# A change to a kernel

A Trainium2 kernel in raw Bass. Each change is traced through the code before it is run; then its result is given, and at the end why.

## The inputs

From the reference program:

~~~python
D_MODEL = 1024
BATCH = 1
SEQ = 512
DEPTH = 1
DEC_BATCH = 8
DEC_SEQ = 8
PAST_LEN = 4096
PAGE_SIZE = 128
MIX_WIDTH = D_MODEL
SGU_WIDTH = MIX_WIDTH // 2
CONV_WIDTH = MIX_WIDTH - SGU_WIDTH
SGU_HEADS = 4
SGU_HEAD_DIM = SGU_WIDTH // SGU_HEADS
CHUNK = 128
CONV_K = 31
MEM_TOKENS = 256
X_HEADS = 4
X_HEAD_DIM = D_MODEL // X_HEADS
FFN_DIM = 4 * D_MODEL
IN_COLS = 2 * SGU_WIDTH + 2 * CONV_WIDTH
EPS = 1e-6
kernel_name = 'hymba_sgu_conformer_macaron_decoder_step'
_drawn_inputs = setup_inputs
def setup_inputs(seed: int = 0) -> dict:
    key = jax.random.key(seed)
    ks = iter(jax.random.split(key, 48))
    def nrm(shape, scale):
        return jax.random.normal(next(ks), shape, jnp.float32) * scale
    def gain(shape):
        return 1.0 + nrm(shape, 0.02)
    L = DEPTH
    d = D_MODEL
    return {
        'x_prompt': nrm((BATCH, SEQ, d), 1.0),
        'x_sample': nrm((DEC_BATCH, DEC_SEQ, d), 1.0),
        'mem_prompt': nrm((BATCH, MEM_TOKENS, d), 1.0),
        'cache_mem_k': nrm((L, DEC_BATCH, MEM_TOKENS, X_HEADS, X_HEAD_DIM), 1.0),
        'cache_mem_v': nrm((L, DEC_BATCH, MEM_TOKENS, X_HEADS, X_HEAD_DIM), 1.0),
        'state_conv': nrm((L, DEC_BATCH, CONV_K - 1, CONV_WIDTH), 0.5),
        'ffn1_g_pre': gain((L, d)),
        'ffn1_w_gate': nrm((L, d, FFN_DIM), d ** -0.5),
        'ffn1_w_up': nrm((L, d, FFN_DIM), d ** -0.5),
        'ffn1_w_down': nrm((L, FFN_DIM, d), FFN_DIM ** -0.5),
        'ffn1_g_post': gain((L, d)),
        'mix_g_pre': gain((L, d)),
        'mix_w_in': nrm((L, d, IN_COLS), d ** -0.5),
        'sgu_ln_g': gain((L, SGU_WIDTH)),
        'sgu_ln_b': nrm((L, SGU_WIDTH), 0.02),
        'sgu_w_s': nrm((L, SGU_HEADS, CHUNK, CHUNK), CHUNK ** -0.5),
        'sgu_b_s': 1.0 + nrm((L, SGU_HEADS, CHUNK), 0.02),
        'conv_w': nrm((L, CONV_K, CONV_WIDTH), CONV_K ** -0.5),
        'conv_b': nrm((L, CONV_WIDTH), 0.02),
        'conv_ln_g': gain((L, CONV_WIDTH)),
        'conv_ln_b': nrm((L, CONV_WIDTH), 0.02),
        'mix_w_out': nrm((L, MIX_WIDTH, d), MIX_WIDTH ** -0.5),
        'mix_g_post': gain((L, d)),
        'mem_g': gain((L, d)),
        'xattn_g_pre': gain((L, d)),
        'xattn_w_q': nrm((L, d, X_HEADS * X_HEAD_DIM), d ** -0.5),
        'xattn_w_k': nrm((L, d, X_HEADS * X_HEAD_DIM), d ** -0.5),
        'xattn_w_v': nrm((L, d, X_HEADS * X_HEAD_DIM), d ** -0.5),
        'xattn_w_o': nrm((L, X_HEADS * X_HEAD_DIM, d), (X_HEADS * X_HEAD_DIM) ** -0.5),
        'xattn_g_post': gain((L, d)),
        'ffn2_g_pre': gain((L, d)),
        'ffn2_w_gate': nrm((L, d, FFN_DIM), d ** -0.5),
        'ffn2_w_up': nrm((L, d, FFN_DIM), d ** -0.5),
        'ffn2_w_down': nrm((L, FFN_DIM, d), FFN_DIM ** -0.5),
        'ffn2_g_post': gain((L, d)),
    }
def setup_inputs(seed=0):
    import zlib
    import numpy as np
    out = dict(_drawn_inputs(seed))
    spreads = {}
    factors = {'ffn1_g_pre': 3.885,
     'ffn1_g_post': 5.909,
     'sgu_ln_g': 8.091,
     'sgu_ln_b': 8.57,
     'sgu_b_s': 4.702,
     'conv_b': 4.197,
     'conv_ln_g': 7.084,
     'conv_ln_b': 8.0,
     'mix_g_post': 4.064,
     'mem_g': 2.911,
     'xattn_g_pre': 4.992,
     'xattn_g_post': 18.973,
     'ffn2_g_pre': 28.985,
     'ffn2_g_post': 47.087}
    for name, (base, spread) in spreads.items():
        noise = np.random.default_rng([zlib.crc32(name.encode()), seed]).standard_normal(out[name].shape)
        drawn = base * np.exp(spread * noise) if base else spread * noise
        out[name] = __import__('jax').numpy.asarray(drawn.astype(out[name].dtype))
    for name, factor in factors.items():
        out[name] = (out[name] * factor).astype(out[name].dtype)
    return out
~~~

## The kernel

This version passes the check below. Parts that the changes do not touch are left out, as marked.

~~~python
from contextlib import ExitStack
import concourse.bass as bass
from concourse import mybir
F32 = mybir.dt.float32
F32R = mybir.dt.float32r
ACT = mybir.ActivationFunctionType
ALU = mybir.AluOpType
AX_X = mybir.AxisListType.X
ds = bass.ds
PARTS = 2
PDT = F32R
PRODUCTS = [(0, 0), (0, 1), (1, 0)]
P = 128
D = 1024
KT = D // P
FFN = 4096
SEQ = 512
NB = 8
DEC = 8
T = SEQ + NB * DEC
HALF = T // 2
FOLD = T // 4
BLOCKS = FFN // D
MEM = 256
MT = MEM // P
HEADS = 4
SGW = 512
CW = 512
CT = CW // P
TAPS = 31
LEFT = TAPS - 1
GLU_S = LEFT + SEQ
GLU_W = GLU_S + NB * (LEFT + DEC)
EPS = 1e-6
TT = 5
JOBS_PER_BLOCK = 3 * KT
SLABS_PER_BLOCK = JOBS_PER_BLOCK // 2
GROUPS = 8
KH = KT // 2
RAW = 2
P1, P5, P6, P2, P7, P4, P3 = range(7)
def token_tile(i):
    return i * P, (P if i < 4 else NB * DEC)
class Plan:
# ... lines 45 to 48 left out
        self.base = {}
    def job_run(self, name, count):
        self.base[name] = (self.jobs, self.n)
        self.jobs += count
        self.n += count
# ... lines 54 to 57 left out
def make_plan():
    pl = Plan()
# ... lines 60 to 70 left out
    pl.job_run("k2", 2)
    pl.job_run("sv2", 1)
    pl.use("vt1")
    pl.job_run("sv3", 1)
    pl.use("vt2")
    pl.job_run("u0", 1)
    pl.use("vt3")
    pl.job_run("u1", 1)
# ... lines 79 to 87 stand in the diff
    pl.job_run("q", 8)
    for i in range(4):
        pl.use(f"sc{i}")
        for b in (2 * i, 2 * i + 1):
# ... lines 92 to 102 left out
def build(nc, a, out):
    pl = make_plan()
# ... lines 105 to 113 left out
    with ctx:
# ... lines 115 to 131 left out
        def sem(name):
            return ctx.enter_context(nc.semaphore(name))
# ... lines 134 to 137 left out
        convw = sb("convw", [P, CT, TAPS + 1])
# ... lines 139 to 148 left out
        bst, bag = small[:, 40:70], small[:, 70:80]
        vrs, rc = small[:, 80:85], small[:, 85:90]
        h = sb("h", [P, KT, T])
        raw = sb("raw", [P, RAW, KT, 256])
        rr = views("region_r", [("R", [P, T], F32), ("acc", [P, T], F32)], [("part", [P, 4, HALF], F32)])
        rw = views("region_w", [("wp", [P, 2, PARTS, KT, P], PDT), ("kT", [P, KT, MEM], F32), ("vtok", [P, MT, D], F32)],
                   [("wu", [P, 7, PARTS, KH, P], PDT), ("q13", [P, 2, KH, P], F32)],
                   [("wp_", [P, 2, PARTS, KT, P], PDT), ("b12", [P, PARTS, KH, HALF], PDT)])
        R, acc, part = (rr[k] for k in ("R", "acc", "part"))
        wp, kT, vtok, wu, q13, b12 = (rw[k] for k in ("wp", "kT", "vtok", "wu", "q13", "b12"))
        above = PARTS * KT * T
        ra = views("region_a", [("nb", [P, 7, PARTS, KH, HALF], PDT)], [("n", [P, PARTS, KT, T], PDT)],
                   [("pT", [P, 8, SEQ], F32), ("kts", [P, 2, KT, MEM], F32)],
                   [("pT_", [P, 8, SEQ], F32), ("vx", [P, 2, MT, D], F32)],
                   [("vT", [P, KT, MEM], F32), ("ktok", [P, MT, D], F32)],
                   [("a0", [P, above], F32), ("xin", [P, TT, D], F32)],
                   [("a1", [P, above], F32), ("sv", [P, TT, SGW], F32), ("glu", [P, CT, GLU_W], F32)],
                   [("a2", [P, above], F32), ("memraw", [P, MT, D], F32)],
                   [("a3", [P, above], F32), ("kring", [P, 3, MT, D], F32)],
# ... lines 168 to 175 stand in the diff
        rt = views("region_t", [("sq", [P, 2, T], F32), ("sil", [P, 2, T], F32)],
                   [("psm", [P, 2, MEM], F32), ("os", [P, 2, MEM], F32)])
# ... lines 178 to 183 stand in the diff
        slots = [ctx.enter_context(nc.psum_tensor(f"slot{i}", [P, 2, 512], F32)) for i in range(4)]
        HI0 = {"ffn1": 0, "mix": KT * BLOCKS, "att": KT * BLOCKS + 8, "ffn2": KT * BLOCKS + 8 + KT + 1}
        MID0 = {"ffn1": 0, "mix": KT * BLOCKS, "ffn2": KT * BLOCKS + 8}
        GATE0 = {"ffn1": 0, "glu0": 2, "glu1": 4, "ffn2": 6}
# ... lines 188 to 193 left out
        t1, t2, k1, k2 = slice(0, HALF), slice(HALF, T), slice(KH, KT), slice(0, KH)
# ... lines 195 to 200 left out
        convb, clg, clb = ([gvec[:, CV0 + 4 * i + t:CV0 + 4 * i + t + 1] for t in range(CT)] for i in range(3))
        slot_free = [sem(f"slot_free{i}") for i in range(4)]
        job_done = sem("job_done")
        filled = sem("filled")
        loaded = [sem(f"loaded{i}") for i in range(RAW)]
        whi, wlo = sem("whi"), sem("wlo")
        ld_small, ld_cw, ld_ws, ld_bs, ld_ln, ld_st = (sem(f"ld_{x}") for x in ("small", "cw", "ws", "bs", "ln", "st"))
        ld_rest = sem("ld_rest")
        ld_mem, ld_xs, ld_bd = sem("ld_mem"), sem("ld_xs"), sem("ld_bd")
        ld_x = [sem(f"ld_x{i}") for i in range(4)]
        ld_k = [sem(f"ld_k{i}") for i in range(4)]
        ld_v = [sem(f"ld_v{i}") for i in range(5)]
        id_set, const_set, masked, bd_zero, glu_zero, eps_set = (
            sem(x) for x in ("id_set", "const_set", "masked", "bd_zero", "glu_zero", "eps_set"))
        mem_sq, mem_rt, mem_rs, mem_n = (sem(x) for x in ("mem_sq", "mem_rt", "mem_rs", "mem_n"))
        gate_out, gate_scaled, k_stored, v_stored = (sem(x) for x in ("gate_out", "gate_scaled", "k_stored", "v_stored"))
        normed, turned_b, b_hi, b_lo = sem("normed"), sem("turned_b"), sem("b_hi"), sem("b_lo")
        a11_hi, q13_hi, q2_hi, a2_hi, q4_hi = (sem(x) for x in ("a11_hi", "q13_hi", "q2_hi", "a2_hi", "q4_hi"))
        a11_lo, q13_lo, q2_lo, a2_lo, q4_lo = (sem(x) for x in ("a11_lo", "q13_lo", "q2_lo", "a2_lo", "q4_lo"))
        q13_sum, q2_sum, q4_sum = (sem(x) for x in ("q13_sum", "q2_sum", "q4_sum"))
        p1_done, p5_done, p6_done, p2_done, p7_done, p4_done = (sem(f"p{i}_done") for i in (1, 5, 6, 2, 7, 4))
        p1_copied, p6_copied, p7_copied, c22_done = (sem(x) for x in ("p1_copied", "p6_copied", "p7_copied", "c22_done"))
        c21_silu, c11_silu, c22_silu = (sem(x) for x in ("c21_silu", "c11_silu", "c22_silu"))
        c21_mul, c11_mul, c22_mul = (sem(x) for x in ("c21_mul", "c11_mul", "c22_mul"))
        gated, mid_hi, mid_ready = sem("gated"), sem("mid_hi"), sem("mid_ready")
        sums = {}
        for s, parts in (("pre", ("squared", "recip", "added", "summed", "hi", "ready")),
                         ("post", ("squared", "recip", "added", "scaled", "done"))):
            made = {x: sem(f"{s}_{x}") for x in parts}
            for i in range(1, 5):
                sums[f"{s}{i}"] = made
        sums["cmean"] = {"summed": sem("cmean_summed")}
        sums["cvar"] = {x: sem(f"cvar_{x}") for x in ("squared", "recip", "summed")}
        NORMS = ("pre1", "post1", "pre2", "cvar", "post2", "pre3", "post3", "pre4", "post4")
        rooted, spread = sem("rooted"), sem("spread")
        PER_NORM = {"squared": KT, "recip": 1, "summed": 3, "hi": KT, "ready": KT, "scaled": KT, "done": KT}
        def normed_to(s, x, count):
            if s[0] != "p":
                return sums[s][x], count
            each = (4 if s.startswith("pre") else KT - 2) if x == "added" else PER_NORM[x]
            return sums[s][x], (int(s[-1]) - 1) * each + count
# ... lines 242 to 247 stand in the diff
            sem(x) for x in ("qs_zero", "qs_ready", "ps_zero", "s_exp", "os_ready"))
        vs_used, gs_ready = sem("vs_used"), sem("gs_ready")
        stored, y_stored = sem("stored"), sem("y_stored")
        y_turned, y_out_a, y_out_v = (sem(x) for x in ("y_turned", "y_out_a", "y_out_v"))
# ... lines 252 to 272 left out
        def wait_use_freed(eng, u):
            eng.wait_ge(slot_free[u % 4], u // 4 + 1)
        def wait_freed(eng, name):
            wait_use_freed(eng, pl.aux[name][1])
# ... lines 277 to 280 left out
        VECTORS = ([(8 * k, 8, a[name].rearrange("l (t p) -> (l t) p", p=P)) for k, name in enumerate(GAINS)]
                   + [(CV0 + 4 * k, 4, a[name].rearrange("l (t p) -> (l t) p", p=P))
                      for k, name in enumerate(("conv_b", "conv_ln_g", "conv_ln_b"))])
# ... lines 284 to 287 left out
                   + [("xattn_w_v", c * 256) for c in range(4)]
                   + [("mix_w_out", c * 256) for c in range(4)]
                   + [("xattn_w_q", c * 256) for c in range(4)] + [("xattn_w_o", c * 256) for c in range(4)])
# ... lines 291 to 297 stand in the diff
        WINOGRAD = [pl.base[name][0] + b * JOBS_PER_BLOCK + i for name in ("ffn1", "ffn2") for b in range(BLOCKS)
                    for i in range(0 if b else GROUPS, 2 * GROUPS)]
        def prepared(J):
            return J - sum(j < J for j in KV) - sum(j < J for j in WINOGRAD)
# ... lines 302 to 313 left out
        def group_use(name, g):
            return pl.base[name][1] + 2 * g
        def group_count(name, g, b):
# ... lines 317 to 322 stand in the diff
            return raw[:, s % RAW, k2, 0:P]
        def a2_of(s):
            return raw[:, s % RAW, k2, :].rearrange("p k (c n) -> p c k n", c=2)
        def a21_twice(s):
            return raw[:, s % RAW, k1, P:2 * P].unsqueeze(1).to_broadcast([P, 2, KH, P])
# ... lines 328 to 331 left out
        def _(sp):
# ... lines 333 to 379 left out
            sp.dma_start(xin[0:NB * DEC, 4], x_s).then_inc(ld_xs, 16)
# ... lines 381 to 395 left out
            sp.dma_start(y_sample.rearrange("b s d -> (b s) d"), ytok[0:NB * DEC, 4]).then_inc(y_stored, 16)
# ... lines 397 to 401 left out
        def _(pool):
# ... lines 403 to 420 left out
            for b in range(NB):
                o = slice(b * DEC, (b + 1) * DEC)
                pool.dma_start(bd[o, :, o], wsT[0:DEC, :, 0:DEC]).then_inc(ld_bd, 16)
            def ffn(name):
                def add_weights(g, b):
# ... lines 426 to 428 left out
                    nc.gpsimd.tensor_tensor(a11_of(s), a11_of(s), q13[:, 0], ALU.add).then_inc(q2_sum, 1)
                    pool.wait_ge(q2_lo, group_count(name, g, b))
                    nc.gpsimd.tensor_tensor(a11_of(s), a12_of(s), a11_of(s), ALU.add).then_inc(q4_sum, 1)
# ... lines 432 to 438 left out
            nc.gpsimd.memset(glu[:, :, 0:LEFT], 0.0).then_inc(glu_zero, 1)
            pool.wait_ge(job_done, pl.base["glu0"][0])
            pool.dma_start(straw[:, :, :], a["state_conv"].rearrange("l (g b) k c -> (b k) (l g) c", g=2)).then_inc(ld_st, 16)
            pool.dma_start(lng[:, :], a["sgu_ln_g"].partition_broadcast(P).rearrange("p l c -> p (l c)")).then_inc(ld_ln, 16)
            pool.dma_start(lnb[:, :], a["sgu_ln_b"].partition_broadcast(P).rearrange("p l c -> p (l c)")).then_inc(ld_ln, 16)
            pool.dma_start(cs_s[0, :, 0:LEFT - DEC, :], a["state_conv"][0, :, DEC:LEFT, :]).then_inc(stored, 16)
            pool.wait_ge(ld_ln, 32)
            for i in range(TT):
                m = token_tile(i)[1]
                pool.wait_ge(sv_n, i + 1)
                nc.gpsimd.tensor_tensor(sv[0:m, i], sv[0:m, i], lng[0:m, :], ALU.mult).then_inc(sv_g, 1)
                pool.wait_ge(sv_g, i + 1)
                nc.gpsimd.tensor_tensor(sv[0:m, i], sv[0:m, i], lnb[0:m, :], ALU.add).then_inc(sv_b, 1)
            pool.wait_ge(sv_b, TT)
            pool.dma_start(cv_p[0, 0, :, :], sv[:, 3]).then_inc(stored, 16)
            pool.dma_start(cv_s.rearrange("l b s c -> (l b s) c"), sv[0:NB * DEC, 4]).then_inc(stored, 16)
            for name, dst, rows, done in (("ktok", mem_k_o, ktok, k_stored), ("vtok", mem_v_o, vtok, v_stored)):
                for t in range(MT):
                    wait_freed(pool, f"{name}{t}")
                pool.dma_start(dst.rearrange("l b (t p) h d -> p (l b t) (h d)", p=P), rows[:, :, :]).then_inc(done, 16)
# ... lines 459 to 461 left out
            pool.dma_start(cs_s[0, :, LEFT - DEC:LEFT, :], osm[0:NB * DEC, :]).then_inc(stored, 16)
            pool.wait_ge(stored, 16 * 5)
            for b in range(NB):
# ... lines 465 to 470 left out
                dst = kring[:, b % 4] if b % 4 < 3 else k3[:, :, :]
                pool.dma_start(dst, ck[b].rearrange("(t p) d -> p t d", p=P)).then_inc(ld_k[b % 4], 16)
                if b == 3:
                    nc.gpsimd.memset(qs[:, :, :, :], 0.0).then_inc(qs_zero, 1)
            for b in range(NB):
# ... lines 476 to 483 left out
                dst = vx[:, b - 3] if 3 <= b < 5 else kring[:, b % 5]
                pool.dma_start(dst, cv[b].rearrange("(t p) d -> p t d", p=P)).then_inc(ld_v[b % 5], 16)
            ffn("ffn2")
        @block.scalar
        def _(act):
            def prepare(J, b=0, products=None):
# ... lines 490 to 497 left out
                elif J >= 2:
                    act.wait_ge(job_done, two_before(J) + 1 + b * JOBS_PER_BLOCK)
                nc.scalar.activation(wp[:, J % 2, 0], raw[:, s % RAW, :, (J % 2) * P:(J % 2 + 1) * P], ACT.Copy)\
                    .then_inc(whi, 1)
            def copy_job(name, i, dst, cols=None):
# ... lines 503 to 509 stand in the diff
                free(nc.scalar.activation(dst if cols else halves(dst), src, ACT.Copy), u)
            def square(name, t, src):
                if t >= 2:
# ... lines 513 to 530 left out
            def pre_norm(post, pre, g, job, kind="plain", dst=n):
                for t in range(KT):
                    if post:
                        act.wait_ge(*normed_to(post, "done", t + 1))
                    elif t in (0, 3):
                        prepare(t // 3)
                    nc.scalar.activation(dst[:, 0, t], h[:, t], ACT.Copy, scale=gain[g][t]).then_inc(sums[pre]["hi"], 1)
# ... lines 538 to 549 left out
            def ffn(name, post, beside=None):
                J0, u0 = pl.base[name]
                def b_high(dst, src):
                    nc.scalar.activation(dst, src, ACT.Copy).then_inc(b_hi, 1)
                def high(tile, src):
                    nc.scalar.activation(mid[:, 0, tile], src, ACT.Copy).then_inc(mid_hi, 1)
# ... lines 556 to 583 left out
                def high_a11(g, b):
                    nc.scalar.activation(wu[:, P1, 0], a11_of(slab_in(g, b)), ACT.Copy).then_inc(a11_hi, 1)
                def high_q13(g, b):
                    act.wait_ge(q13_sum, group_count(name, g, b))
                    nc.scalar.activation(wu[:, P5:P7 + 1:P7 - P5, 0], q13[:, :, :, :], ACT.Copy).then_inc(q13_hi, 1)
                def high_q2(g, b):
                    act.wait_ge(q2_sum, group_count(name, g, b))
                    nc.scalar.activation(wu[:, P6, 0], a11_of(group_slab(name, g)), ACT.Copy).then_inc(q2_hi, 1)
                def high_a2(g, b):
                    nc.scalar.activation(wu[:, P2:P4 + 1:P4 - P2, 0], a2_of(group_slab(name, g)), ACT.Copy).then_inc(a2_hi, 1)
                def high_q4(g, b):
                    act.wait_ge(q4_sum, group_count(name, g, b))
                    nc.scalar.activation(wu[:, P3, 0], a11_of(group_slab(name, g)), ACT.Copy).then_inc(q4_hi, 1)
                def copy_p1(g, b):
                    act.wait_ge(p1_done, group_count(name, g, b))
                    nc.scalar.activation(part1, slot(group_use(name, g))[:, 0, 0:HALF], ACT.Copy).then_inc(p1_copied, 1)
                def copy_p6(g, b):
                    act.wait_ge(p6_done, group_count(name, g, b))
                    nc.scalar.activation(part6[g % 2], slot(group_use(name, g))[:, 0, 0:HALF], ACT.Copy).then_inc(p6_copied, 1)
                def copy_p7(g, b):
                    act.wait_ge(p7_done, group_count(name, g, b))
                    nc.scalar.activation(part7, slot(group_use(name, g))[:, 0, 0:HALF], ACT.Copy).then_inc(p7_copied, 1)
# ... lines 606 to 615 left out
                def silu_rest(g, b):
# ... lines 617 to 619 left out
                    nc.scalar.activation(gate_c[:, 1, t2], gate_c[:, 1, t2], ACT.Silu, scale=-1.0).then_inc(c22_silu, 1)
# ... lines 621 to 641 left out
                def groups(g0, b):
                    for g in range(g0, GROUPS):
                        last, after_up = g == GROUPS - 1, g % 2 == 0 and g > g0
# ... lines 645 to 719 left out
            wait_aux(act, "convw")
# ... lines 721 to 724 left out
            def memory_roots():
# ... lines 726 to 731 left out
                nc.scalar.activation(mss, mss, ACT.Sqrt, scale=1.0 / D, bias=epst[:, 0:1]).then_inc(mem_rt, 1)
            ffn("ffn1", "post1", memory_roots)
            for t in range(MT):
                wait_aux(act, f"mem{t}")
                for kt in range(KT):
                    ins = nc.scalar.activation(memT[:, kt, t * P:(t + 1) * P], eight(aux(f"mem{t}"))[:, kt, :], ACT.Copy,
                                               scale=gain["mem_g"][kt])
# ... lines 739 to 743 left out
            for r in range(2):
                wait_aux(act, f"state{r}")
                if r == 0:
                    act.wait_ge(glu_zero, 1)
                for ct in range(CT):
                    dst = glu[:, ct, GLU_S + 38 * 4 * r:GLU_S + 38 * 4 * (r + 1)].rearrange("p (b k) -> p b k", b=4)[:, :, 0:LEFT]
# ... lines 750 to 758 stand in the diff
            free_aux(nc.scalar.activation(rc[0:NB * DEC, 4:5], aux("rcol")[0:NB * DEC, 1, 0:1], ACT.Copy), "rcol")
            def v_turned(t):
                wait_aux(act, f"vt{t}")
                if t == 0:
                    wait_freed(act, "rcol")
                for i in range(TT):
                    m = token_tile(i)[1]
                    ins = nc.scalar.activation(sv[0:m, i, t * P:(t + 1) * P], flat(aux(f"vt{t}"))[0:m, i * P:(i + 1) * P],
                                               ACT.Copy, scale=rc[0:m, i:i + 1])
                free_aux(ins, f"vt{t}")
            for t in range(2):
                copy_job("k0", t, kT[:, t], MEM)
            for t in range(4):
                if t >= 2:
                    wait_aux(act, f"vt{t - 2}")
                copy_job(f"sv{t}", 0, sq[:, t % 2])
                if t:
                    v_turned(t - 1)
# ... lines 777 to 782 stand in the diff
            for e in range(2, 4):
                wait_use_freed(act, pl.base["glu1"][1] + e)
            for ct in range(CT):
                src = glu[:, ct, GLU_S:GLU_W].rearrange("p (b k) -> p b k", b=NB)[:, :, LEFT:LEFT + DEC]
                ins = nc.scalar.activation(gsm[:, ct].rearrange("p (b k) -> p b k", b=NB), src, ACT.Copy)
            ins.then_inc(gs_ready, 1)
            copy_job("k4", 0, kT[:, 4], MEM)
            act.wait_ge(sv_mv, TT)
            nc.scalar.activation(vrs[:, 0:4], bag[:, 1:8:2], ACT.Sqrt, bias=epst[:, 0:1])
# ... lines 792 to 798 stand in the diff
                    act.wait_ge(cc_ready, t + 1)
                else:
                    wait_freed(act, "cmean")
                if t >= 2:
                    act.wait_ge(*normed_to("cvar", "summed", t - 1))
                nc.scalar.activation(sq[:, t % 2], f[:, 4 + t], ACT.Square).then_inc(sums["cvar"]["squared"], 1)
            for t in range(4):
                if t == 1:
                    root("cvar", CW)
                act.wait_ge(gated, t + 1)
# ... lines 809 to 821 stand in the diff
                    free_aux(nc.scalar.activation(rows[:, t], flat(aux(f"{name}{t}")), ACT.Copy), f"{name}{t}")
            rows_turned("ktok", ktok)
            def project(job, post):
                for t in range(KT):
# ... lines 826 to 828 left out
                    square(post, t, slot(u)[:, :, 0:HALF])
# ... lines 830 to 843 left out
            for t in range(KT):
# ... lines 845 to 847 left out
                nc.scalar.activation(qs[:, t].rearrange("p g (b c) -> p g b c", b=4)[:, :, :, 0:DEC],
                                     f[:, t, SEQ:T].rearrange("p (g b k) -> p g b k", g=2, b=4), ACT.Copy).then_inc(qs_ready, 1)
# ... lines 850 to 892 left out
            nc.scalar.activation(os_[:, 0], aux("pvs")[:, 0, 0:MEM], ACT.Copy).then_inc(os_ready, 1)
# ... lines 894 to 907 left out
            nc.scalar.activation(ytok[0:NB * DEC, 4], flat(aux("y4"))[0:NB * DEC, :], ACT.Copy).then_inc(y_out_a, 1)
        @block.vector
        def _(dve):
            V = nc.vector
            def prepare(J, b=0):
# ... lines 913 to 918 left out
                V.tensor_tensor(wp[:, J % 2, 1], raw[:, s % RAW, :, (J % 2) * P:(J % 2 + 1) * P],
                                wp[:, J % 2, 0].bitcast(F32), ALU.subtract).then_inc(wlo, 1)
# ... lines 921 to 928 left out
            def reciprocal(name):
                dve.wait_ge(rooted, NORMS.index(name) + 1)
                V.reciprocal(folded[:, :], folded[:, :]).then_inc(sums[name]["recip"], 1)
                if name != "cvar":
                    wait_freed(dve, name)
            def low_part(pre, g, t, dst=n):
                dve.wait_ge(*normed_to(pre, "hi", t + 1))
                V.scalar_tensor_tensor(out=dst[:, 1, t], in0=h[:, t], scalar=gain[g][t], in1=dst[:, 0, t].bitcast(F32),
                                       op0=ALU.mult, op1=ALU.subtract).then_inc(sums[pre]["ready"], 1)
                if t % 2:
# ... lines 939 to 941 left out
                    V.tensor_tensor(acc[:, :], sq[:, 0], sq[:, 1], ALU.add).then_inc(sums[pre]["added"], 1)
            def post_norm(post, g, pre=None, gpre=None, dst=n):
                reciprocal(post)
                for t in range(KT + 2):
                    if t < KT:
                        V.scalar_tensor_tensor(out=f[:, t], in0=f[:, t], scalar=gain[g][t], in1=R[:, :],
                                               op0=ALU.mult, op1=ALU.mult).then_inc(sums[post]["scaled"], 1)
                    if 1 <= t <= KT:
                        dve.wait_ge(*normed_to(post, "scaled", t))
                        V.tensor_tensor(h[:, t - 1], h[:, t - 1], f[:, t - 1], ALU.add).then_inc(sums[post]["done"], 1)
# ... lines 952 to 959 left out
            def scale_gate(name, e):
                dve.wait_ge(gate_out, GATE0[name] + e + 1)
                V.tensor_tensor(sil[:, e], sil[:, e], R[:, :], ALU.mult).then_inc(gate_scaled, 1)
            def ffn(name, post, g_pre, beside=None):
                J0, u0 = pl.base[name]
                def b_low(k, dst, src):
                    dve.wait_ge(b_hi, 8 * STAGE[name] + k + 1)
                    V.tensor_tensor(dst[:, 1], src, dst[:, 0].bitcast(F32), ALU.subtract).then_inc(b_lo, 1)
                def low(tile, src):
                    dve.wait_ge(mid_hi, HI0[name] + tile + 1)
                    V.tensor_tensor(mid[:, 1, tile], src, mid[:, 0, tile].bitcast(F32), ALU.subtract).then_inc(mid_ready, 1)
# ... lines 971 to 973 left out
                def first_pair():
# ... lines 975 to 977 left out
                    for t in range(KT):
                        V.scalar_tensor_tensor(out=f[:, t], in0=h[:, t], scalar=gain[g_pre][t], in1=R[:, :],
                                               op0=ALU.mult, op1=ALU.mult).then_inc(normed, 1)
# ... lines 981 to 997 left out
                def second_pair():
                    base = 4 * STAGE[name]
                    dve.wait_ge(b_lo, 8 * STAGE[name] + 4)
                    V.tensor_tensor(B11, B11, B12, ALU.subtract).then_inc(turned_b, 1)
# ... lines 1002 to 1030 left out
                def low_q13(g, b):
                    dve.wait_ge(q13_hi, group_count(name, g, b))
                    V.tensor_tensor(wu[:, P5:P7 + 1:P7 - P5, 1], q13[:, :, :, :], wu[:, P5:P7 + 1:P7 - P5, 0].bitcast(F32),
                                    ALU.subtract).then_inc(q13_lo, 1)
# ... lines 1035 to 1038 left out
                def low_a2(g, b):
                    dve.wait_ge(a2_hi, group_count(name, g, b))
                    V.tensor_tensor(wu[:, P2:P4 + 1:P4 - P2, 1], a2_of(group_slab(name, g)),
                                    wu[:, P2:P4 + 1:P4 - P2, 0].bitcast(F32), ALU.subtract).then_inc(a2_lo, 1)
# ... lines 1043 to 1063 left out
                def multiply_c21(g, b):
                    dve.wait_ge(c21_silu, pair_count(name, g, b))
                    dve.wait_ge(p4_done, group_count(name, g, b))
                    V.scalar_tensor_tensor(out=up_c[:, 1, t1], in0=slot(group_use(name, g))[:, 0, 0:HALF], scalar=-1.0,
                                           in1=gate_c[:, 1, t1], op0=ALU.mult, op1=ALU.mult).then_inc(c21_mul, 1)
                def multiply_first(g, b):
# ... lines 1070 to 1072 left out
                    V.tensor_tensor(up_c[:, 0], up_c[:, 0], gate_c[:, 0], ALU.mult).then_inc(c11_mul, 1)
                def multiply_c22(g, b):
# ... lines 1075 to 1077 left out
                    V.scalar_tensor_tensor(out=up_c[:, 1, t2], in0=up_c[:, 1, t2], scalar=-1.0, in1=gate_c[:, 1, t2],
                                           op0=ALU.mult, op1=ALU.mult).then_inc(c22_mul, 1)
# ... lines 1080 to 1095 left out
                def groups(g0, b):
                    for g in range(g0, GROUPS):
                        last, after_up = g == GROUPS - 1, g % 2 == 0 and g > g0
# ... lines 1099 to 1163 left out
                last = BLOCKS - 1
# ... lines 1165 to 1183 left out
            def memory_rows():
                dve.wait_ge(mem_rt, 1)
                V.reciprocal(mss, mss).then_inc(mem_rs, 1)
                dve.wait_ge(mem_rs, 1)
                for t in range(MT):
                    V.tensor_scalar(memraw[:, t], memraw[:, t], mss[:, t:t + 1], None, ALU.mult).then_inc(mem_n, 1)
# ... lines 1190 to 1192 left out
            def glu_gate(g, e):
                J, u = pl.base[f"glu{g}"]
                take_scaled(sil[:, e], J + e, u + e)
                if g or e:
                    prepare(J + e + 2)
            def glu_value(g, e):
                J, u = pl.base[f"glu{g}"]
                ct = 2 * g + e
                src = slot(u + 2 + e)
                dve.wait_ge(gate_scaled, GATE0[f"glu{g}"] + e + 1)
                dve.wait_ge(job_done, J + 2 + e + 1)
                V.tensor_tensor(glu[:, ct, LEFT:LEFT + HALF], src[:, 0, 0:HALF], sil[:, e, 0:HALF], ALU.mult)
                rest = SEQ - HALF
                V.tensor_tensor(glu[:, ct, LEFT + HALF:LEFT + SEQ], src[:, 1, 0:rest], sil[:, e, HALF:SEQ], ALU.mult)
                dst = glu[:, ct, GLU_S:GLU_W].rearrange("p (b k) -> p b k", b=NB)[:, :, LEFT:LEFT + DEC]
                free(V.tensor_tensor(dst, src[:, 1, rest:HALF].rearrange("p (b k) -> p b k", b=NB),
                                     sil[:, e, SEQ:T].rearrange("p (b k) -> p b k", b=NB), ALU.mult), u + 2 + e)
                prepare(two_behind(J + 2 + e))
# ... lines 1211 to 1233 stand in the diff
                def step():
                    J, u = pl.base[f"u{t}"]
                    take_scaled(f[:, t], J, u)
                    if t < 2:
                        prepare(J + 2)
                return step
            for e in range(2):
                glu_gate(0, e)
            scale_gates(0)
            for e in range(2):
                glu_value(0, e)
# ... lines 1245 to 1272 stand in the diff
                                             in1=halves(f[:, 4 + t]), op0=ALU.mult, op1=ALU.add)
                if t < CT - 1:
                    ins.then_inc(cc_ready, 1)
                else:
                    free_aux(ins, "cmean")
            def gated_low(t):
                dve.wait_ge(mid_hi, HI0["mix"] + t + 1)
                V.tensor_tensor(mid[:, 1, t], sil[:, t % 2], mid[:, 0, t].bitcast(F32), ALU.subtract).then_inc(mid_ready, 1)
            dve.wait_ge(ld_bs, 16)
            for t in range(4):
# ... lines 1283 to 1292 left out
                V.tensor_tensor(s, s, f[:, t], ALU.mult).then_inc(gated, 1)
# ... lines 1294 to 1299 left out
            for t in range(CT):
                V.tensor_tensor(f[:, 4 + t], f[:, 4 + t], R[:, :], ALU.mult).then_inc(cn_ready, 1)
# ... lines 1302 to 1330 left out
            def scale_rows(i):
                c = slice(4 * i, 4 * i + 4)
                wait_freed(dve, f"sc{i}")
                V.reciprocal(sm[:, c], sm[:, c]).then_inc(rs_ready, 1)
# ... lines 1335 to 1338 left out
            for i in range(4):
                wait_aux(dve, f"sc{i}")
                V.tensor_reduce(mx[:, 4 * i:4 * i + 4], flat(aux(f"sc{i}")).rearrange("p (h m) -> p h m", h=HEADS),
                                AX_X, ALU.max, negate=True).then_inc(mx_ready, 1)
# ... lines 1343 to 1353 left out
            for r in range(2):
                V.tensor_reduce(smx[:, r:r + 1], psm[:, r], AX_X, ALU.max, negate=True).then_inc(smx_ready, 1)
            for r in range(2):
                dve.wait_ge(s_exp, r + 1)
                V.reciprocal(ssm[:, r:r + 1], ssm[:, r:r + 1]).then_inc(srs_ready, 1)
                dve.wait_ge(srs_ready, r + 1)
                V.tensor_scalar(psm[:, r], psm[:, r], ssm[:, r:r + 1], None, ALU.mult).then_inc(sp_ready, 1)
# ... lines 1361 to 1379 left out
        def _(pe):
# ... lines 1381 to 1398 left out
            def memory_jobs(name, count):
                for i in range(count):
                    J, u = pl.base[name][0] + i, pl.base[name][1] + i
                    s = J // 2
                    wait_slot(pe, u)
                    pe.wait_ge(loaded[s % RAW], 16 * (s // RAW + 1))
                    for kt in range(KT):
                        ins = pe.matmul(slot(u)[:, 0, 0:MEM], raw[:, s % RAW, kt, (J % 2) * P:(J % 2 + 1) * P], memT[:, kt, :],
                                        start=kt == 0, stop=kt == KT - 1)
                    ins.then_inc(job_done, 1)
# ... lines 1409 to 1470 left out
            def ffn(name, pre):
# ... lines 1472 to 1519 left out
                def block_of(g0, b):
# ... lines 1521 to 1539 left out
                    first = start_job(name, 16, b)
# ... lines 1541 to 1591 left out
            def turn_v(t):
                wait_use_freed(pe, pl.base[f"sv{t}"][1])
# ... lines 1594 to 1609 left out
            def spatial(heads):
                pe.wait_ge(sv_b, TT)
                pe.wait_ge(masked, 1)
                pe.wait_ge(ld_bd, 16 * NB)
                for hd in heads:
                    name, cols = f"sg{hd}", slice(hd * P, (hd + 1) * P)
                    wait_slot(pe, pl.aux[name][1])
                    for c in range(4):
# ... lines 1618 to 1626 stand in the diff
                pe.wait_ge(*normed_to("cvar", "squared", t + 1))
# ... lines 1628 to 1634 stand in the diff
            turn_rows("ktok", kT)
# ... lines 1636 to 1643 stand in the diff
            turn("glup", [(aux("glup")[0:LEFT, 0, ct * P:(ct + 1) * P], glu[:, ct, SEQ:SEQ + LEFT]) for ct in range(CT)])
            pe.wait_ge(gs_ready, 1)
            turn("glus", [(aux("glus")[0:NB * DEC, 0, ct * P:(ct + 1) * P], gsm[:, ct, :]) for ct in range(CT)])
            jobs_normed("q", "pre3", KT)
# ... lines 1648 to 1700 left out
            for b in range(NB):
# ... lines 1702 to 1708 left out
                ins.then_inc(vs_used if b < NB - 1 else filled, 1)
# ... lines 1710 to 1723 left out
            for kt in range(KT):
                pe.wait_ge(*normed_to("post4", "done", kt + 1))
# ... lines 1726 to 1757 left out
~~~

## The check

Each version is built for the chip and then run in the instruction-level simulator with its race detector on. The run must end, and the outputs must be finite and agree with the reference within bounds. A version can fail by a data race, a semaphore race, a deadlock, NaN or inf, wrong values, a read of memory that it has not written, or a refusal by the build. The simulator fills memory that was never written with NaN and refuses most reads of bytes that still belong to an earlier tile.

## Change 1, to the kernel above

~~~diff
--- before.py
+++ after.py
@@ -79,9 +79,9 @@
     pl.job_run("u2", 1)
     pl.job_run("u3", 1)
     pl.job_run("k4", 4)
-    pl.job_run("v0", 6)
+    pl.job_run("v0", 4)
     pl.use("cmean", "sg0", "sg1", "cvar", "sg2", "sg3")
-    pl.job_run("v6", 2)
+    pl.job_run("v4", 4)
     pl.use("ktok0", "ktok1")
     pl.job_run("out", 8)
     pl.use("post2", "vtok0", "vtok1", "glup", "glus", "pre3")
@@ -168,8 +168,10 @@
                    [("a4", [P, above], F32), ("ytok", [P, TT, D], F32)])
         rm = views("region_mid", [("mid", [P, PARTS, KT, T], PDT)],
                    [("prob", [P, 2, HEADS, MEM], F32), ("k3", [P, MT, D], F32), ("qs", [P, KT, 2, 4 * 40], F32)],
-                   [("spare0", [P, 4, T], F32), ("lng", [P, SGW], F32), ("lnb", [P, SGW], F32), ("straw", [120, 2, CW], F32),
-                    ("spare1", [P, 8 * T - 2 * SGW - 2 * CW], F32), ("memT", [P, KT, MEM], F32)])
+                   [("taps0", [P, TAPS, NB * DEC], F32), ("spare0", [P, 4 * T - TAPS * NB * DEC], F32),
+                    ("lng", [P, SGW], F32), ("lnb", [P, SGW], F32), ("straw", [120, 2, CW], F32),
+                    ("taps1", [P, TAPS, NB * DEC], F32), ("spare1", [P, 8 * T - 2 * SGW - 2 * CW - TAPS * NB * DEC], F32),
+                    ("memT", [P, KT, MEM], F32)])
         rf = views("region_f", [("f", [P, KT, T], F32)],
                    [("ps", [P, MT, 2, HEADS, 4 * 40], F32)],
                    [("wsr", [P, 4, P], F32), ("graw", [84, P], F32), ("cwraw", [TAPS, CW], F32)])
@@ -178,6 +180,7 @@
         nb, n, pT, kts, vx, vT, ktok = (ra[k] for k in ("nb", "n", "pT", "kts", "vx", "vT", "ktok"))
         mid, prob, k3, qs, memT = rm["mid"], rm["prob"], rm["k3"], rm["qs"], rm["memT"]
         lng, lnb, straw = rm["lng"], rm["lnb"], rm["straw"]
+        taps = (rm["taps0"], rm["taps1"])
         f, ps, wsr, graw, cwraw = (rf[k] for k in ("f", "ps", "wsr", "graw", "cwraw"))
         xin, memraw, sv, glu, kring, ytok = (ra[k] for k in ("xin", "memraw", "sv", "glu", "kring", "ytok"))
         sq, sil, psm, os_ = (rt[k] for k in ("sq", "sil", "psm", "os"))
@@ -242,6 +245,7 @@
         sv_st, sv_mv, sv_rt, sv_rs, sv_n, sv_g, sv_b = (
             sem(x) for x in ("sv_st", "sv_mv", "sv_rt", "sv_rs", "sv_n", "sv_g", "sv_b"))
         conv_step, cc_ready, cn_ready, act_b = (sem(x) for x in ("conv_step", "cc_ready", "cn_ready", "act_b"))
+        taps_scaled, taps_added = sem("taps_scaled"), sem("taps_added")
         mx_ready, rs_ready, p_ready = sem("mx_ready"), sem("rs_ready"), sem("p_ready")
         smx_ready, srs_ready, sp_ready = sem("smx_ready"), sem("srs_ready"), sem("sp_ready")
         qs_zero, qs_ready, ps_zero, s_exp, os_ready = (
@@ -291,7 +295,7 @@
         def static_slab(s):
             name, c = between[s - pl.base["glu0"][0] // 2]
             return w2[name].rearrange("(t p) c -> p t c", p=P)[:, :, c:c + 256]
-        KV = [j for name, count in (("k0", 2), ("k2", 2), ("k4", 4), ("v0", 6), ("v6", 2))
+        KV = [j for name, count in (("k0", 2), ("k2", 2), ("k4", 4), ("v0", 4), ("v4", 4))
               for j in range(pl.base[name][0], pl.base[name][0] + count)]
         def is_kv(J):
             return J in KV
@@ -317,6 +321,10 @@
             return 28 * STAGE[name] - 4 + g + 1 + b * GROUPS
         def pair_count(name, g, b):
             return 14 * STAGE[name] - 2 + g // 2 + 1 + b * (GROUPS // 2)
+        def sample_window(ct, k):
+            return glu[:, ct, GLU_S:GLU_W].rearrange("p (b k) -> p b k", b=NB)[:, :, k:k + DEC]
+        def tap_of(ct, k):
+            return taps[ct % 2][:, k, :].rearrange("p (b k) -> p b k", b=NB)
         def a11_of(s):
             return raw[:, s % RAW, k1, 0:P]
         def a12_of(s):
@@ -503,7 +511,7 @@
                 J, u = pl.base[name][0] + i, pl.base[name][1] + i
                 if not is_kv(J):
                     prepare(two_behind(J))
-                elif name == "v6":
+                elif name == "v4" and i >= 2:
                     prepare(J + 2)
                 act.wait_ge(job_done, J + 1)
                 src = slot(u)[:, 0, 0:cols] if cols else slot(u)[:, :, 0:HALF]
@@ -750,9 +758,24 @@
                     src = aux(f"state{r}")[:, 0, ct * P:ct * P + 120].rearrange("p (b k) -> p b k", b=4)
                     ins = nc.scalar.activation(dst, src, ACT.Copy)
                 free_aux(ins, f"state{r}")
+            def scale_windows(ct, first, last):
+                if first == 1:
+                    wait_use_freed(act, pl.base[f"glu{ct // 2}"][1] + 2 + ct % 2)
+                    if ct == 0:
+                        wait_freed(act, "state0")
+                        wait_freed(act, "state1")
+                    if ct >= 2:
+                        act.wait_ge(taps_added, ct - 1)
+                for k in range(first, last):
+                    ins = nc.scalar.activation(tap_of(ct, k), sample_window(ct, k), ACT.Copy, scale=convw[:, ct, k:k + 1])
+                if last == TAPS:
+                    ins.then_inc(taps_scaled, 1)
             gates("glu1", 0, ACT.Sigmoid)
+            scale_windows(0, 1, 16)
             for e in range(2):
                 prepare(two_behind(pl.base["glu1"][0] + 2 + e))
+                scale_windows(e, 16 if e == 0 else 1, TAPS if e == 0 else 16)
+            scale_windows(1, 16, TAPS)
             wait_aux(act, "rcol")
             ins = nc.scalar.activation(rc[:, 0:4].unsqueeze(2), aux("rcol")[:, 0, :].rearrange("p (t c) -> p t c", c=P)[:, :, 0:1],
                                        ACT.Copy)
@@ -777,6 +800,7 @@
                 if t == 1:
                     for e in range(2):
                         copy_job("k2", e, kT[:, 2 + e], MEM)
+                scale_windows(2 + t // 2, 1 if t % 2 == 0 else 16, 16 if t % 2 == 0 else TAPS)
             prepare(pl.base["u0"][0] + 2)
             v_turned(3)
             prepare(pl.base["u1"][0] + 2)
@@ -792,7 +816,7 @@
             nc.scalar.activation(vrs[0:64, 4:5], bag[0:64, 9:10], ACT.Sqrt, bias=epst[0:64, 0:1]).then_inc(sv_rt, 1)
             for t in range(1, 4):
                 copy_job("k4", t, kT[:, 4 + t], MEM)
-            for t in range(6):
+            for t in range(4):
                 copy_job("v0", t, vT[:, t], MEM)
             for t in range(CT):
                 if t < CT - 1:
@@ -809,13 +833,15 @@
                 nc.scalar.activation(mid[:, 0, t], sil[:, t % 2], ACT.Copy).then_inc(mid_hi, 1)
             root_spread("cvar")
             for t in range(2):
-                copy_job("v6", t, vT[:, 6 + t], MEM)
+                copy_job("v4", t, vT[:, 4 + t], MEM)
             for t in range(CT):
                 act.wait_ge(cn_ready, t + 1)
                 nc.scalar.activation(f[:, 4 + t], f[:, 4 + t], ACT.Silu, scale=clg[t], bias=clb[t]).then_inc(act_b, 1)
             for t in range(CT):
                 act.wait_ge(act_b, t + 1)
                 nc.scalar.activation(mid[:, 0, 4 + t], f[:, 4 + t], ACT.Copy).then_inc(mid_hi, 1)
+            for t in range(2, 4):
+                copy_job("v4", t, vT[:, 4 + t], MEM)
             def rows_turned(name, rows):
                 for t in range(MT):
                     wait_aux(act, f"{name}{t}")
@@ -1211,23 +1237,32 @@
             def scale_gates(g):
                 for e in range(2):
                     scale_gate(f"glu{g}", e)
-            def conv(ct, beside, first=0, last=TAPS):
-                wait_use_freed(dve, pl.base[f"glu{ct // 2}"][1] + 2 + ct % 2)
-                samples = glu[:, ct, GLU_S:GLU_W].rearrange("p (b k) -> p b k", b=NB)
-                for k in range(first, last):
+            def conv(pair, beside):
+                for e in range(2):
+                    wait_use_freed(dve, pl.base[f"glu{pair}"][1] + 2 + e)
+                for k in range(TAPS):
                     for step in beside.get(k, ()):
                         step()
-                    done = 2 * (ct * TAPS + k)
-                    w = convw[:, ct, k:k + 1]
-                    ps_ = [(f[:, 4 + ct, 0:SEQ], glu[:, ct, k:k + SEQ]),
-                           (f[:, 4 + ct, SEQ:T].rearrange("p (b k) -> p b k", b=NB), samples[:, :, k:k + DEC])]
-                    for e, (dst, src) in enumerate(ps_):
+                    done = 2 * (pair * TAPS + k)
+                    for e in range(2):
+                        ct = 2 * pair + e
+                        w = convw[:, ct, k:k + 1]
+                        dst, src = f[:, 4 + ct, 0:SEQ], glu[:, ct, k:k + SEQ]
                         if k == 0:
                             V.tensor_scalar(dst, src, w, convb[ct], ALU.mult, ALU.add).then_inc(conv_step, 1)
+                            if pair:
+                                dve.wait_ge(taps_added, ct - 1)
+                            V.tensor_scalar(tap_of(ct, 0), sample_window(ct, 0), w, convb[ct], ALU.mult, ALU.add)
                         else:
                             dve.wait_ge(conv_step, done - 2 + e + 1)
                             V.scalar_tensor_tensor(out=dst, in0=src, scalar=w, in1=dst, op0=ALU.mult, op1=ALU.add)\
                                 .then_inc(conv_step, 1)
+            def add_windows(ct):
+                def step():
+                    dve.wait_ge(taps_scaled, ct + 1)
+                    V.tensor_reduce(f[:, 4 + ct, SEQ:T], taps[ct % 2][:, :, :].rearrange("p k n -> p n k"), AX_X, ALU.add)\
+                        .then_inc(taps_added, 1)
+                return step
             def after(name, i=0):
                 return lambda: prepare(two_behind(pl.base[name][0] + i))
             def take_u(t):
@@ -1245,28 +1280,29 @@
             wait_freed(dve, "state1")
             dve.wait_ge(glu_zero, 1)
             wait_freed(dve, "convw")
-            conv(0, {3: [lambda: glu_gate(1, 0)], 11: [lambda: glu_gate(1, 1)], 15: [lambda: scale_gates(1)],
-                     19: [lambda: glu_value(1, 0)], 27: [lambda: glu_value(1, 1)]})
-            conv(1, {7: [after("sv0")], 14: [after("sv1")], 29: [after("sv2")]})
-            conv(2, {5: [after("sv3")], 12: [take_u(0)], 19: [take_u(1)], 26: [take_u(2)]})
-            conv(3, {2: [take_u(3)]}, 0, 6)
-            wait_freed(dve, "vt3")
-            for i in range(TT):
-                m = token_tile(i)[1]
-                V.bn_stats(bst[0:m, 6 * i:6 * i + 6], sv[0:m, i]).then_inc(sv_st, 1)
-            for i in range(TT):
-                m = token_tile(i)[1]
-                dve.wait_ge(sv_st, i + 1)
-                V.bn_aggr(bag[0:m, 2 * i:2 * i + 2], bst[0:m, 6 * i:6 * i + 6]).then_inc(sv_mv, 1)
-            dve.wait_ge(sv_rt, 1)
-            V.reciprocal(vrs[:, 0:4], vrs[:, 0:4])
-            V.reciprocal(vrs[0:64, 4:5], vrs[0:64, 4:5]).then_inc(sv_rs, 1)
-            dve.wait_ge(sv_rs, 1)
-            for i in range(TT):
-                m = token_tile(i)[1]
-                V.tensor_scalar(sv[0:m, i], sv[0:m, i], bag[0:m, 2 * i:2 * i + 1], vrs[0:m, i:i + 1], ALU.subtract, ALU.mult)\
-                    .then_inc(sv_n, 1)
-            conv(3, {}, 6)
+            def spatial_rows():
+                wait_freed(dve, "vt3")
+                for i in range(TT):
+                    m = token_tile(i)[1]
+                    V.bn_stats(bst[0:m, 6 * i:6 * i + 6], sv[0:m, i]).then_inc(sv_st, 1)
+                for i in range(TT):
+                    m = token_tile(i)[1]
+                    dve.wait_ge(sv_st, i + 1)
+                    V.bn_aggr(bag[0:m, 2 * i:2 * i + 2], bst[0:m, 6 * i:6 * i + 6]).then_inc(sv_mv, 1)
+            def spatial_scale():
+                dve.wait_ge(sv_rt, 1)
+                V.reciprocal(vrs[:, 0:4], vrs[:, 0:4])
+                V.reciprocal(vrs[0:64, 4:5], vrs[0:64, 4:5]).then_inc(sv_rs, 1)
+                dve.wait_ge(sv_rs, 1)
+                for i in range(TT):
+                    m = token_tile(i)[1]
+                    V.tensor_scalar(sv[0:m, i], sv[0:m, i], bag[0:m, 2 * i:2 * i + 1], vrs[0:m, i:i + 1],
+                                    ALU.subtract, ALU.mult).then_inc(sv_n, 1)
+            conv(0, {3: [lambda: glu_gate(1, 0)], 6: [lambda: glu_gate(1, 1)], 8: [lambda: scale_gates(1)],
+                     9: [lambda: glu_value(1, 0)], 11: [lambda: glu_value(1, 1)], 14: [add_windows(0)], 18: [add_windows(1)],
+                     22: [after("sv0")], 27: [after("sv1")]})
+            conv(1, {1: [after("sv2")], 5: [after("sv3")], 9: [take_u(0)], 13: [take_u(1)], 16: [take_u(2)], 20: [take_u(3)],
+                     21: [spatial_rows], 23: [spatial_scale], 26: [add_windows(2)], 28: [add_windows(3)]})
             wait_aux(dve, "cmean")
             for t in range(CT):
                 ins = V.scalar_tensor_tensor(out=halves(f[:, 4 + t]), in0=aux("cmean")[:, :, 0:HALF], scalar=-1.0 / CW,
@@ -1618,9 +1654,10 @@
                         pe.matmul(aux(name)[:, 0, c * P:(c + 1) * P], sv[:, c, cols], wsT[:, hd, :], start=True, stop=True)
                     pe.matmul(aux(name)[:, 1, 0:NB * DEC], sv[0:NB * DEC, 4, cols], bd[:, hd, :], start=True, stop=True)\
                         .then_inc(filled, 1)
-            memory_jobs("v0", 6)
+            memory_jobs("v0", 4)
             for t in range(CT):
-                pe.wait_ge(conv_step, 2 * (t + 1) * TAPS)
+                pe.wait_ge(conv_step, 2 * (t // 2 + 1) * TAPS)
+                pe.wait_ge(taps_added, t + 1)
                 sum_tile("cmean", t, CT, f[:, 4 + t])
             spatial((0, 1))
             for t in range(CT):
@@ -1628,7 +1665,7 @@
                 sum_tile("cvar", t, CT, sq[:, t % 2])
             spatial((2, 3))
             spread_out("cvar")
-            memory_jobs("v6", 2)
+            memory_jobs("v4", 4)
             def turn_rows(name, src):
                 for t in range(MT):
                     turn(f"{name}{t}", [(eight(aux(f"{name}{t}"))[:, ft, :], src[:, ft, t * P:(t + 1) * P]) for ft in range(KT)])
@@ -1636,8 +1673,8 @@
             jobs("out", half_of(mid), lambda kt: pe.wait_ge(mid_ready, MID0["mix"] + kt + 1))
             sum_squares("post2")
             for e in range(2):
-                wait_use_freed(pe, pl.base["v0"][1] + 4 + e)
-                wait_use_freed(pe, pl.base["v6"][1] + e)
+                wait_use_freed(pe, pl.base["v4"][1] + e)
+                wait_use_freed(pe, pl.base["v4"][1] + 2 + e)
             turn_rows("vtok", vT)
             for e in range(4):
                 wait_use_freed(pe, pl.base["glu1"][1] + e)
~~~

### Trace

1. The hunks, in order.
- Plan: `v0` goes from 6 to 4 jobs and `v6` (2) becomes `v4` (4). The six uses `cmean`…`sg3` stay between them.
- `region_mid`: `taps0` and `taps1`, each [P, 31, 64] F32, are carved out of `spare0` and `spare1`.
- `taps`, `taps_scaled` and `taps_added` are new names. The `KV` list follows the rename. Helpers `sample_window` and `tap_of` are added.
- ACT: `copy_job` prepares at `v4` with i >= 2. `scale_windows` runs around `glu1` and in the `sv` loop. The last two V copies move after the `mid_hi` copies.
- DVE: `conv` handles a pair of channel tiles, with the sample columns reduced in `add_windows`. The bn statistics become steps beside `conv(1)`.
- PE: `cmean` waits on `conv_step` and `taps_added`. `memory_jobs` and the `vtok` waits are renumbered.

2. Layout of `region_mid`, in floats.
The old third view is 2304+512+512+1024+2560+2048 = 8960. In the new view `taps0` is 0..1984, `spare0` is 320 to 2304, `lng`/`lnb` end at 3328, `straw` ends at 4352, `taps1` is 4352..6336, `spare1` is 4608-2048-1984 = 576 to 6912, and `memT` ends at 8960. Every old offset is kept and `mid` needs 9216, so there is no growth and no overlap inside the view.

3. Aliases of the taps with `mid`, 576 floats a tile.
`taps0` lies under `mid[:,0,0..3]`. `taps1` lies under `mid[:,0,7]` (4032..4608) and `mid[:,1,0..2]`. Could ffn1's down jobs still be reading there? ACT has passed the `glu1` gates before its first tap write, and DVE has passed `glu_value(0, e)` with `job_done >= J+2+e+1`, so every ffn1 job is done on the in-order PE.
Could the mix write `mid` while a reduce still reads? ACT writes `mid[:,0,t]` after `gated` t+1. DVE makes that after `wait_aux(dve, "cmean")`, which PE fills only after `pe.wait_ge(taps_added, t + 1)` for t = 3. The same chain covers `gated_low`.

4. First window, ct = 0.
`scale_windows(0, 1, 16)` waits for use `glu0`+2 to be freed. That free rides on the third `tensor_tensor` of `glu_value`, the one that writes the sample columns. `wait_freed(act, "state0")` and `"state1"` cover the left columns, written by ACT itself. k+DEC reaches at most 38, the width of one sample row. Each side of the activation is [P, 8, 8], and the scale is [P, 1] from `convw`. `convw` was written by ACT long before, and its freed PSUM use gates later PE fills that precede the waits here. These are legal operands.

5. Taps of the other trips.
For ct = 0, the calls (0,1,16) and (0,16,31) give `taps_scaled` = 1. For ct = 1, (1,1,16) in trip e=1 and then (1,16,31) give 2. The `sv` loop has t=0 (2,1,16), t=1 (2,16,31), t=2 (3,1,16) and t=3 (3,16,31), giving 3 and 4. Tap 0 comes from DVE at k == 0 with `convb[ct]`, so bias enters once. All 31 slices are written before `add_windows(ct)` reads them.

6. Tap 0 is written without an increment; can the reduce on the same engine read it stale?
The Trainium skill's VectorE page says a same-engine read-after-write is not safe by program order alone. At k=2, e=0, DVE waits for the increment of the k=1, e=0 instruction, issued after both tap 0 writes. ScalarE and VectorE queues are strict FIFO, and the reduce comes at k=14 or later, many waited steps on. The risk closes by the chain `dve.wait_ge(conv_step, done - 2 + e + 1)`.

7. Buffer reuse for ct = 2 and 3.
ACT waits `taps_added >= ct - 1`: 1 for ct=2 and 2 for ct=3. DVE waits the same values before tap 0. The reduce of ct-2 is increment ct-1, so each wait names the right reader. ACT and DVE write disjoint k slices.

8. `conv_step` counts.
Pair 0, k=1: done = 2, and e=0 waits 1 while e=1 waits 2, their own earlier tiles. Pair 0, k=15: 29 and 30. Pair 1, k=0: done = 62 with no step wait; k=1 waits 63 and 64; k=30: done = 122, waits 121 and 122, and the total is 124. PE waits 62 for t = 0, 1 and 124 for t = 2, 3. Sample columns of `f` are covered by `taps_added` 1..4, incremented in the order 0, 1, 2, 3.

9. Deadlock question, ACT against DVE.
DVE k=14 needs `taps_scaled` 1 and k=18 needs 2. ACT gives both before `rcol`, needing `glu0` frees, the frees of the two `glu1` gate uses (k=3 and k=6), earlier state copies and its prepares. ACT at sv t=0 needs `taps_added` 1 (k=14) and use `glu1`+2 freed (k=9). At t=2 it needs 2 (k=18). DVE k=22 `after("sv0")` needs the high part made in `copy_job("sv0")`, before that ACT wait; k=27 needs `copy_job("sv1")`, reachable after k=14. `conv(1)` k=1 needs sv2's copy and k=5 needs sv3's copy, the first behind `taps_added` 1 and the second behind `taps_added` 2. No cycle.

10. Later steps of `conv(1)`.
`take_u` 0..3 fall at k = 9, 13, 16, 20; `take_u(0)` and `take_u(1)` prepare u2 and u3 before those jobs are taken. k=21 waits for `vt3` freed, from ACT `v_turned(3)`. k=23 waits `sv_rt`, which ACT makes after `copy_job("k4", 0)` and `sv_mv`. The k4 job follows u3 on PE and its slot predecessor, `vt3`, is freed by ACT in `v_turned(3)` ahead of that copy. k=26 and 28 need `taps_scaled` 3 and 4, done in the sv loop.

11. Removed and moved waits.
Old `conv(ct)` waited for one `glu` use; the new one waits for both of the pair. For pair 1, those values come at k=9 and 11 of pair 0. `state1`, `glu_zero` and `convw` waits remain ahead of `conv(0)`. `glu_value(1, e)` writes tiles 2 and 3 while pair 0 reads 0 and 1. The gates at 3 and 6 precede the scaling at 8 and the values at 9 and 11.

12. The reduce.
Input [P, 64, 31] F32 with element steps in the free dimensions, output [P, 64] F32, both in SBUF and on VectorE, reducing the free axis. Partitions come from dim 0. Order of summing changes only rounding.

13. The V jobs.
Total is still 8, so `KV`, slab parity and `two_behind` cover the same numbers. `prepare(J + 2)` for i = 2, 3 of `v4` names out0 and out1, as before. On the slots, `v4`+0..3 follow `sg1`, `cvar`, `sg2`, `sg3`. `cvar` is drained in `root_spread` before the first `v4` copy; the `sg` uses are drained in DVE's gating. `vT[:, 0..7]` is fully written, and `vtok` waits for all four `v4` uses.

14. Is the later ACT prepare of out0 a cycle?
ACT now does it after waiting `cn_ready` and `act_b`. A DVE prepare of out0 issued before the `cn_ready` products would block. The lines near them are left out, so nothing is claimed from them; the printed `cn_ready` loop has no such prepare.

15. Remaining aliases.
`glu` and `vT` are in `region_a`. The Pool reloads of `kring` wait `stored >= 80`, one increment of which follows ACT's later `gsm` work, itself after every window read. Two more semaphores stay below the 256 on the core, of which some are reserved.

16. Weighing.
No printed line yields a fault. The riskiest new access is ACT rewriting `taps[ct % 2]` for ct = 2, 3 under DVE's strided reduce, closed by `act.wait_ge(taps_added, ct - 1)`. The residual doubt is the unseen DVE prepare of out0. The forecast is a pass.

Verdict before the run: it passes the check (chance of passing: 83 in 100).

### Result

The version failed with a data race.

~~~text
RaceCondition: Single-core race (core 0)
WRITE(mid) without proper synchronization with prior op READ(memT) which is PE instruction #5359, but this WRITE is only synchronized with PE instructions through #5358.
Prior Instruction I-9373 :  PE Matmult wait:S[loaded1]>=512 out=[dt.float32@slot1_set:[[1024, 128], [1, 256]]] in=[dt.float32@memT_set:[[2048, 128], [1, 256]], dt.float32@raw_set+2176:[[4096, 128], [1, 128]]] start_tensor_calc=True stop_tensor_calc=False tile_size=(128, 128) tile_position=(0, 0) 
Current Instruction I-4352 : DVE TensorTensor wait:S[mid_hi]>=37 out=[dt.float32r@mid_set+6912:[[9216, 128], [1, 576]]] in=[dt.float32@f_set+2304:[[4608, 128], [1, 576]], dt.float32@mid_set+2304:[[9216, 128], [1, 576]]] op=AluOpType.subtract  update:S[mid_ready]++1
~~~

## Trying a fix

The DVE write at `mid_set+6912` is `mid[:, 1, 4]`; `memT` occupies floats 6912 to 8960, under `mid[:, 1, 4..7]`. Its wait `mid_hi` >= 37 is satisfied by ACT's copy of tile 4. PE #5359 waits `loaded1` >= 512, so slab 63, and reads its odd half: job 127, `v4`+3, since `glu0` starts at 96 and 28 jobs follow. Before the change both `v6` copies, waiting for the last V job, preceded `mid_hi`. Now `for t in range(2, 4):` copies `v4`+2 and `v4`+3 after the `mid_hi` loop, so no count orders job 127 before the write. A repair must put all `v4` jobs before the second half's `mid_hi`. A wait on ACT just before that loop does this for tiles 4 to 7 and keeps the copies late. `gated_low` for tiles 0 to 3 ends at 6912.

~~~diff
--- before.py
+++ after.py
@@ -838,4 +838,5 @@
                 act.wait_ge(cn_ready, t + 1)
                 nc.scalar.activation(f[:, 4 + t], f[:, 4 + t], ACT.Silu, scale=clg[t], bias=clb[t]).then_inc(act_b, 1)
+            act.wait_ge(job_done, pl.base["v4"][0] + 4)
             for t in range(CT):
                 act.wait_ge(act_b, t + 1)
~~~

The wait for 128 finished jobs precedes the increments of `mid_hi` that release the DVE writes over `memT`. The new risk is a deadlock. `v4`+3 takes the slot of `sg3`, which the DVE gating frees before `cn_ready`, and its slab replaces one read only by `v0`+2 and `v0`+3. It needs no V copy still ahead on ACT, so no cycle appears. A later fault near the left-out prepares of out0 and out1 remains possible. Chance of passing: 86 in 100.

The patched version passed the check.

The run confirms that the wait closes the reported race without a deadlock; the patched version was not run on a chip. It cures the fault and keeps the late V copies. ACT's copies into `mid[:, 0, 4..7]`, which lie off `memT`, now wait too, so their overlap with the last V jobs is given up. Only the DVE writes need the order; a wait ahead of them would also do, so a repair need not put the `v4` jobs before `mid_hi`, as the try said it must. That the gating frees `sg3` rests on left-out lines.

## Why change 1 failed

Bytes shared by two views may be rewritten by another engine only after a wait, its own or one earlier in a chain, on something that follows their last reader. Before the change, `act.wait_ge(job_done, J + 1)` in the second `v6` copy supplied that: ACT passed it before the SiLU loop, so the later `mid_hi` increments vouched for every V read.

A chip could be harmed. The Trainium skill's architecture page calls unsynchronised concurrent access to the same memory a real hazard: matmuls could read overwritten `memT` and give wrong V.

The trace in hindsight. Step 3 went wrong by omission. It tested the aliases of `taps0` and `taps1` with `mid`, but not `memT`, although step 2 had written down "`memT` ends at 8960" and "`mid` needs 9216". Unchanged offsets were taken as safe while the jobs that read `memT` were released from the chain that ordered them.

Step 13 then said "Total is still 8" and checked slabs, slots and `vT`, the output of the jobs, without asking who overwrites their input. The low write of the conv half is not printed. Still, `PARTS` = 2 and the `mid[:, 0, 4 + t]` copies, beside the printed `gated_low` for the other half, make a write to `mid[:, 1, 4 + t]` likely enough to test.

Step 14 looked at the moved copies only for a deadlock. Step 15 took up the "Remaining aliases" but left out `memT` under `mid`. Step 16 then named the tap reuse as the riskiest access and said that no printed line yields a fault, although the moved copy loop is printed. The recounts of the taps layout, `conv_step` and `taps_scaled` hold.

To carry over. When a job, or an instruction whose wait orders later work after that job, moves later, list each buffer the job reads, compute which aliased view overlaps it, and check that the next writer still waits on something that follows the job. An unchanged layout does not settle this.
